# A change to a kernel

A Trainium2 kernel in Tile. Each change is traced through the code before it is run; then its result is given, and at the end why.

## The inputs

From the reference program:

~~~python
D_MODEL = 1024
BATCH = 1
SEQ = 1024
DEPTH = 1
N_META = 16
BLOCK = 128
MIX_WIDTH = D_MODEL
HG_HEADS = 4
HG_DK = 128
HG_DV = (MIX_WIDTH // 2) // HG_HEADS
SB_HEADS = 8
SB_DH = (MIX_WIDTH // 2) // SB_HEADS
HG_KEY = HG_HEADS * HG_DK
HG_VAL = HG_HEADS * HG_DV
SB_W = SB_HEADS * SB_DH
IN_COLS = 2 * HG_KEY + 2 * HG_VAL + 3 * SB_W
D_FF = ((8 * D_MODEL // 3 + 127) // 128) * 128
RMS_EPS = 1e-6
kernel_name = "hymba_hgrn2_stickbreaking_macaron"
_drawn_inputs = setup_inputs
def setup_inputs(seed: int = 0) -> dict:
    key = jax.random.key(seed)
    ks = jax.random.split(key, 16)
    f32 = jnp.float32
    nrm = lambda k, shape, s: jax.random.normal(k, shape, f32) * s
    gain = lambda k, shape: 1.0 + 0.02 * jax.random.normal(k, shape, f32)
    return {
        "x": jax.random.normal(ks[0], (BATCH, SEQ, D_MODEL), f32),
        "meta_tokens": nrm(ks[1], (N_META, D_MODEL), 1.0),
        "ffn1_norm": gain(ks[2], (DEPTH, D_MODEL)),
        "ffn1_w_in": nrm(ks[3], (DEPTH, D_MODEL, 2 * D_FF), D_MODEL ** -0.5),
        "ffn1_w_out": nrm(ks[4], (DEPTH, D_FF, D_MODEL), D_FF ** -0.5),
        "mix_norm": gain(ks[5], (DEPTH, D_MODEL)),
        "w_in": nrm(ks[6], (DEPTH, D_MODEL, IN_COLS), D_MODEL ** -0.5),
        "hgrn_lb_logits": nrm(ks[7], (DEPTH + 1, HG_KEY), 0.5),
        "hgrn_out_norm": gain(ks[8], (DEPTH, HG_VAL)),
        "sb_q_norm": gain(ks[9], (DEPTH, SB_DH)),
        "sb_k_norm": gain(ks[10], (DEPTH, SB_DH)),
        "w_out": nrm(ks[11], (DEPTH, MIX_WIDTH, D_MODEL), MIX_WIDTH ** -0.5),
        "ffn2_norm": gain(ks[12], (DEPTH, D_MODEL)),
        "ffn2_w_in": nrm(ks[13], (DEPTH, D_MODEL, 2 * D_FF), D_MODEL ** -0.5),
        "ffn2_w_out": nrm(ks[14], (DEPTH, D_FF, D_MODEL), D_FF ** -0.5),
    }
def setup_inputs(seed=0):
    import zlib
    import numpy as np
    out = dict(_drawn_inputs(seed))
    spreads = {}
    factors = {'meta_tokens': 3.144,
     'ffn1_norm': 5.987,
     'mix_norm': 3.866,
     'hgrn_lb_logits': 2.742,
     'hgrn_out_norm': 24.694,
     'sb_q_norm': 31.146,
     'sb_k_norm': 29.159,
     'ffn2_norm': 21.654}
    for name, (base, spread) in spreads.items():
        noise = np.random.default_rng([zlib.crc32(name.encode()), seed]).standard_normal(out[name].shape)
        drawn = base * np.exp(spread * noise) if base else spread * noise
        out[name] = __import__('jax').numpy.asarray(drawn.astype(out[name].dtype))
    for name, factor in factors.items():
        out[name] = (out[name] * factor).astype(out[name].dtype)
    return out
~~~

## The kernel

This version passes the check below. Lines that stand in the diff are not repeated here, as marked.

~~~python
# ... lines 1 to 4 stand in the diff
import concourse.tile as tile
from concourse import mybir
from concourse.bass_utils import run_bass_kernel_spmd
F32 = mybir.dt.float32
F32R = mybir.dt.float32r
BF16 = mybir.dt.bfloat16
U8 = mybir.dt.uint8
AF = mybir.ActivationFunctionType
ALU = mybir.AluOpType
PSUM = bass.MemoryType.PSUM
DRAM = bass.MemoryType.DRAM
P = 128
D = 1024
KT = D // P
SEQ = 1024
META = 16
T = META + SEQ
D_FF = 2816
EPS = 1e-6
THIRDS = [(0, 352), (352, 344), (696, 344)]
# ... lines 25 to 30 stand in the diff
        self.a, self.out = ins, out
    def pool(self, name, bufs=1, space=None, ctx=None):
        kw = {} if space is None else {"space": space}
        return (ctx or self.ctx).enter_context(
            self.tc.tile_pool(name=name, bufs=bufs, **kw)
        )
    def column(self, src, n, name):
        t = self.const.tile([P, n], F32, name=name)
        self.nc.sync.dma_start(t, src.rearrange("(k p) -> p k", p=P))
        return t
    def setup(self):
        nc, a = self.nc, self.a
        self.const = c = self.pool("const")
        self.dram = self.pool("scratch", space=DRAM)
        self.ident = c.tile([P, P], F32, name="ident")
        nc.vector.memset(self.ident, 1.0)
        nc.gpsimd.affine_select(
            out=self.ident, in_=self.ident, pattern=[[-1, P]],
            compare_op=ALU.is_equal, fill=0.0, base=0, channel_multiplier=1,
        )
        self.ones_d = c.tile([P, P], F32, name="ones_d")
        nc.vector.memset(self.ones_d, 1.0 / D)
        self.ones_v = c.tile([P, P], F32, name="ones_v")
        nc.vector.memset(self.ones_v, 1.0 / P)
        self.ones_h = c.tile([P, P], F32, name="ones_h")
        nc.vector.memset(self.ones_h, 0.0)
        for h in range(2):
            nc.vector.memset(self.ones_h[64 * h : 64 * h + 64, 64 * h : 64 * h + 64], 1.0 / 64)
        self.ident_b = c.tile([P, P], BF16, name="ident_b")
        nc.vector.tensor_copy(self.ident_b, self.ident)
        self.neg_b = c.tile([P, P], BF16, name="neg_b")
        nc.vector.memset(self.neg_b, 0.0)
        nc.gpsimd.affine_select(
            out=self.neg_b, in_=self.neg_b, pattern=[[-1, P]],
            compare_op=ALU.is_gt, fill=NEG, base=0, channel_multiplier=1,
        )
        self.eps = c.tile([P, 1], F32, name="eps")
        nc.vector.memset(self.eps, EPS)
        self.masks = c.tile([P, len(LEVELS), P], U8, name="masks")
        sd = c.tile([P, P], F32, name="sd")
        for i, n in enumerate(LEVELS):
            nc.vector.memset(sd, 1.0)
            nb = P // (2 * n)
            v = sd.rearrange("s (b r) -> s b r", r=2 * n)
            lo = sd.rearrange("s (b h r) -> s b h r", h=2, r=n)[:, :, 0, :]
            nc.vector.memset(lo, 0.0)
            nc.gpsimd.affine_select(
                out=v, in_=v, pattern=[[-2 * n, nb], [0, 2 * n]],
                compare_op=ALU.is_ge, fill=0.0, base=0, channel_multiplier=1,
            )
            nc.gpsimd.affine_select(
                out=v, in_=v, pattern=[[2 * n, nb], [0, 2 * n]],
                compare_op=ALU.is_gt, fill=0.0, base=n, channel_multiplier=-1,
            )
            nc.vector.tensor_copy(self.masks[:, i, :], sd)
        self.g1 = self.column(a["ffn1_norm"][0], KT, "g1")
        self.gm = self.column(a["mix_norm"][0], KT, "gm")
        self.g2 = self.column(a["ffn2_norm"][0], KT, "g2")
        self.og = self.column(a["hgrn_out_norm"][0], 4, "og")
        self.qg = c.tile([P, 1], F32, name="qg")
        self.kg = c.tile([P, 1], F32, name="kg")
        for h in range(2):
            s = slice(64 * h, 64 * h + 64)
            nc.sync.dma_start(self.qg[s], a["sb_q_norm"].rearrange("a d -> d a"))
            nc.sync.dma_start(self.kg[s], a["sb_k_norm"].rearrange("a d -> d a"))
        self.qg8 = c.tile([P, 1], F32, name="qg8")
        nc.vector.tensor_scalar_mul(self.qg8, self.qg, 1.0 / 8.0)
        l0 = self.column(a["hgrn_lb_logits"][0], 4, "l0")
        l1 = self.column(a["hgrn_lb_logits"][1], 4, "l1")
        mx = c.tile([P, 4], F32, name="mx")
        nc.vector.tensor_max(mx, l0, l1)
        nc.vector.tensor_sub(l0, l0, mx)
        nc.vector.tensor_sub(l1, l1, mx)
        nc.vector.tensor_sub(mx, l0, l1)
        self.lb = c.tile([P, 4], F32, name="lb")
        self.lbc = c.tile([P, 4], F32, name="lbc")
        nc.scalar.activation(self.lb, mx, AF.Sigmoid)
        nc.scalar.activation(self.lbc, mx, AF.Sigmoid, scale=-1.0)
    def weights(self, name, raw, split, ctx):
        self.wp = self.pool(name, ctx=ctx)
        self.raw_bufs, self.w_bufs = raw, split
    def split_w(self, view):
        nc = self.nc
        n = int(np.prod(view.shape[1:]))
        raw = self.wp.tile([P, n], F32, tag="raw", name="raw", bufs=self.raw_bufs)
        if len(view.shape) == 3:
            nc.sync.dma_start(raw.rearrange("p (k f) -> p k f", k=view.shape[1]), view)
        else:
            nc.sync.dma_start(raw, view)
        hi = self.wp.tile([P, n], F32R, tag="wh", name="wh", bufs=self.w_bufs)
        nc.scalar.copy(hi, raw)
        lo = self.wp.tile([P, n], F32R, tag="wl", name="wl", bufs=self.w_bufs)
        nc.vector.tensor_sub(lo, raw, hi.bitcast(F32))
# ... lines 124 to 140 stand in the diff
        acc = pool.tile([P, n], F32, tag="nacc", name="nacc", bufs=2)
        nc.scalar.activation(acc, hT[:, 0, c0 : c0 + n], AF.Square)
        for k in range(1, KT):
            sq = pool.tile([P, n], F32, tag="nsq", name="nsq", bufs=2)
            nc.scalar.activation(sq, hT[:, k, c0 : c0 + n], AF.Square)
            nc.vector.tensor_add(acc, acc, sq)
        ps = pps.tile([P, n], F32, tag=tag, name="nps")
        nc.tensor.matmul(ps, self.ones_d, acc, start=True, stop=True)
        r = pool.tile([P, n], F32, tag="nr", name="nr", bufs=2)
        nc.scalar.activation(r, ps, AF.Sqrt, bias=self.eps)
        nc.vector.reciprocal(r, r)
        for k in range(KT):
            t = pool.tile([P, n], F32, tag="nsq", name="nt", bufs=2)
            nc.vector.scalar_tensor_tensor(
                t, hT[:, k, c0 : c0 + n], gain[:, k : k + 1], r, ALU.mult, ALU.mult
            )
            nc.scalar.copy(xh[:, k, c0 : c0 + n], t)
            nc.gpsimd.tensor_sub(xl[:, k, c0 : c0 + n], t, xh[:, k, c0 : c0 + n].bitcast(F32))
    def ffn(self, hT, xh, xl, w_in, w_out, chunks, act, pin, pout, after_chunk, last_group=4):
        nc = self.nc
        nft = D_FF // P
        groups, f = [], 0
        while f < nft - last_group:
            n = min(2, nft - last_group - f)
            groups.append(list(range(f, f + n)))
            f += n
        groups.append(list(range(f, nft)))
        ring = {}
        def stage_in(ft):
            wg = self.col_tile(w_in, ft * P)
            wu = self.col_tile(w_in, D_FF + ft * P)
            for ci, (c0, n) in enumerate(chunks):
                g = pin.tile([P, n], F32, tag="in", name="g")
                self.product(g, wg, xh, xl, c0, n)
                u = pin.tile([P, n], F32, tag="in", name="u")
                self.product(u, wu, xh, xl, c0, n)
                sg = act.tile([P, n], F32, tag="sg", name="sg", bufs=2)
                nc.scalar.activation(sg, g, AF.Silu)
                nc.vector.tensor_mul(sg, sg, u)
                ah = act.tile([P, n], F32R, tag=f"ah{ci}", name="ah", bufs=self.act_bufs)
                nc.scalar.copy(ah, sg)
                al = act.tile([P, n], F32R, tag=f"al{ci}", name="al", bufs=self.act_bufs)
                nc.gpsimd.tensor_sub(al, sg, ah.bitcast(F32))
                ring[ft, ci] = ah, al
        def stage_out(group, last):
            ws = [self.split_w(w_out[ft * P : (ft + 1) * P, :]) for ft in group]
            for ci, (c0, n) in enumerate(chunks):
                for m in range(KT):
                    s = slice(m * P, (m + 1) * P)
                    o = pout.tile([P, n], F32, tag="out", name="o")
                    for i, ft in enumerate(group):
                        (wh, wl), (ah, al) = ws[i], ring[ft, ci]
                        end = i == len(group) - 1
                        nc.tensor.matmul(o, wh[:, s], ah, start=i == 0, stop=False)
                        nc.tensor.matmul(o, wl[:, s], ah, start=False, stop=False)
                        nc.tensor.matmul(o, wh[:, s], al, start=False, stop=end)
                    h = hT[:, m, c0 : c0 + n]
                    nc.vector.scalar_tensor_tensor(h, o, 0.5, h, ALU.mult, ALU.add)
                if last:
                    after_chunk(c0, n)
        pending = None
        for gi, group in enumerate(groups):
            for j, ft in enumerate(group):
                stage_in(ft)
                if j == 0 and pending is not None:
                    stage_out(pending, False)
                    pending = None
            pending = group
        stage_out(pending, True)
    def load_x(self, hT, pool, pps):
        nc, a = self.nc, self.a
        x, meta = a["x"][0], a["meta_tokens"]
        for c0, n in THIRDS:
            for r0 in range(c0, c0 + n, P):
                m = min(P, c0 + n - r0)
                row = pool.tile([P, D], F32, tag="row", name="row", bufs=2)
                if r0 == 0:
                    nc.sync.dma_start(row[:META], meta)
                    nc.scalar.dma_start(row[META:m], x[: m - META])
                else:
                    nc.sync.dma_start(row[:m], x[r0 - META : r0 - META + m])
                for q in range(2):
                    ps = pps.tile([P, 4, P], F32, tag="out", name="xps")
                    for k in range(4):
                        s = (4 * q + k) * P
                        nc.tensor.transpose(ps[:, k, :m], row[:m, s : s + P], self.ident[:m, :m])
                    dst = hT[:, 4 * q : 4 * q + 4, r0 : r0 + m]
                    if q == 0:
                        nc.scalar.copy(dst, ps[:, :, :m])
                    else:
                        nc.vector.tensor_copy(dst, ps[:, :, :m])
    def store_out(self, hT, pool, pps, c0, n):
        nc = self.nc
        for r0 in range(c0, c0 + n, P):
            for q in range(2):
                row = pool.tile([P, 512], F32, tag="nsq", name="orow", bufs=2)
                ps = pps.tile([P, 4, P], F32, tag="in", name="yps")
                for k in range(4):
                    nc.tensor.transpose(ps[:, k, :], hT[:, 4 * q + k, r0 : r0 + P], self.ident)
                dst = row.rearrange("p (k c) -> p k c", k=4)
                if q == 0:
                    nc.scalar.copy(dst, ps)
                else:
                    nc.vector.tensor_copy(dst, ps)
# ... lines 245 to 255 stand in the diff
        nc.vector.reciprocal(r, r)
        return r
    def project(self, xh, xl, col, chunks, use):
# ... lines 259 to 266 stand in the diff
        nc.tensor.transpose(ps[:META, :], vT[:, :META], self.ident)
        evac(ps, None)
        for q in range(2):
            ps = self.ptr.tile([P, 4, P], F32, tag="tr", name="vps4")
            for j in range(4):
# ... lines 272 to 282 stand in the diff
            nc.scalar.activation(KB[:, s], ps, AF.Sigmoid, scale=-1.0)
            nc.vector.tensor_scalar(
# ... lines 285 to 300 stand in the diff
            if q is None:
                nc.vector.tensor_copy(vm, ps[:META, :])
# ... lines 303 to 308 stand in the diff
                ps = self.pz.tile([P, 4, P], F32, tag="z", name="lvl")
                for j in range(4):
                    c = 4 * half + j
                    nc.tensor.matmul(
                        ps[:, j, :], KB[:, META + c * P : META + (c + 1) * P],
                        QA[:, c * P : (c + 1) * P], start=True, stop=True,
                    )
                if i is None:
                    m = self.ident.unsqueeze(1).broadcast_to([P, 4, P])
                    nc.vector.tensor_mul(attn[half], ps, m)
                else:
                    m = self.masks[:, i, :].unsqueeze(1).broadcast_to([P, 4, P])
# ... lines 321 to 326 stand in the diff
            if n <= 8:
                kb = KB.rearrange("p (b h r) -> p b h r", h=2, r=n)
                tk = tn[:, : T // n].rearrange("p (b h) -> p b h", h=2)
            else:
                kb = KB[:, META:].rearrange("p (b h r) -> p b h r", h=2, r=n)
                tk = tn[:, 1 : 1 + SEQ // n].rearrange("p (b h) -> p b h", h=2)
# ... lines 333 to 340 stand in the diff
            o = 0 if n <= 8 else 1
# ... lines 342 to 347 stand in the diff
        kms = pool.tile([META, P], F32, tag="kms", name="kms")
        nc.vector.tensor_copy(kms, km[:META, :])
        kn = pool.tile([P, 8, P], F32, tag="F", name="kn")
        for q in range(2):
            ps = self.ptr.tile([P, 4, P], F32, tag="tr", name="knp")
            for j in range(4):
# ... lines 354 to 359 stand in the diff
        nc.vector.tensor_copy(S[:, 0, :], ps)
        for q in range(2):
            ps = self.ptr.tile([P, 4, P], F32, tag="tr", name="up")
            js = [j for j in range(4) if 4 * q + j < 7]
            for j in js:
                c = 4 * q + j
                nc.tensor.matmul(ps[:, j, :], kn[:, c, :], vr[:, c, :], start=True, stop=True)
            for j in js:
                c = 4 * q + j
                nc.vector.scalar_tensor_tensor(
# ... lines 370 to 376 stand in the diff
                c = 4 * half + j
                nc.tensor.matmul(
                    ps[:, j, :], S[:, c, :], QA[:, c * P : (c + 1) * P], start=True, stop=False
                )
                nc.tensor.matmul(
# ... lines 382 to 400 stand in the diff
        lo = pool.tile([P, 512], F32R, tag="olo", name="olo", bufs=2)
        nc.scalar.copy(hi, t)
        nc.vector.tensor_sub(lo, t, hi.bitcast(F32))
        s = slice(512 * half, 512 * half + 512)
        nc.sync.dma_start(oD[k, :, 0, s], hi.bitcast(F32))
# ... lines 406 to 429 stand in the diff
            src = ps.unsqueeze(1) if q is None else ps
            hi = pool.tile([P, nj, P], F32R, tag="ohi", name="vhi", bufs=2)
            lo = pool.tile([P, nj, P], F32R, tag="olo", name="vlo", bufs=2)
            nc.scalar.copy(hi[:m], src[:m])
# ... lines 434 to 484 stand in the diff
                n = min(size, nk - s0)
                z = self.pz.tile([P, n], F32, tag="z", name="z")
                last = s0 + n == nk
                nc.tensor.matmul(z, q, ks[0][:, s0 : s0 + n], start=True, stop=False)
                nc.tensor.matmul(z, q, ks[1][:, s0 : s0 + n], start=False, stop=not last)
                if last:
                    nc.tensor.matmul(
                        z[:, n - P :], self.ident_b, self.neg_b, start=False, stop=True
                    )
                nc.scalar.activation(keep[:, s0 : s0 + n], z, AF.Sigmoid, scale=-1.0)
                nc.scalar.activation(sig[:, s0 : s0 + n], z, AF.Sigmoid)
            kv = keep[:, 1 : nk + 1][:, ::-1]
            nc.vector.tensor_tensor_scan(
# ... lines 498 to 504 stand in the diff
                for j, (s0, m) in enumerate(grp):
                    nc.tensor.transpose(ps[:m, j, :], sig[:, s0 : s0 + m], self.ident)
                spans = [(0, 1, META), (1, len(grp), P)] if g0 == 0 else [(0, len(grp), P)]
                for j0, j1, m in spans:
                    d = wh[:m, g0 + j0 : g0 + j1, bi * P : (bi + 1) * P]
                    nc.scalar.copy(d, ps[:m, j0:j1, :])
                    nc.vector.tensor_sub(
                        wl[:m, g0 + j0 : g0 + j1, bi * P : (bi + 1) * P],
                        ps[:m, j0:j1, :], d.bitcast(F32),
                    )
        return wh, wl
    def sb_values(self, acc, v, wt, b0):
        nc = self.nc
        passes = [(0, 0), (1, 0), (0, 1)]
        for j in range(b0 + 3):
            m = META if j == 0 else P
            c = slice(128, 256) if j == b0 + 2 else slice(0, 256)
            for i, (a, b) in enumerate(passes):
                nc.tensor.matmul(
# ... lines 524 to 542 stand in the diff
                self.a["w_out"][0][k0 * P : (k0 + 4) * P, m * P : (m + 1) * P]
                .rearrange("(k p) f -> p k f", p=P)
            )
            ps = self.pproj.tile([P, n], F32, tag="proj", name="wo")
            self.product(ps, w, oT[0], oT[1], 0, n)
            h = hT[:, m, c0 : c0 + n]
            if k0 == 0:
                res = pool.tile([P, 512], F32, tag="res", name="res", bufs=2)
                nc.sync.dma_start(res, hD[m, :, c0 : c0 + n])
# ... lines 552 to 557 stand in the diff
        self.setup()
        hD = self.dram.tile([KT, P, T], F32, name="hD")
        qD = self.dram.tile([4, P, 2, SEQ], F32, name="qD")
        kD = self.dram.tile([4, P, 2, T], F32, name="kD")
        vD = self.dram.tile([4, P, 2, 9, P], F32, name="vD")
        oD = self.dram.tile([8, P, 2, SEQ], F32, name="oD")
        with ExitStack() as c0:
            with ExitStack() as c1:
                px = self.pool("xhat1", ctx=c1)
                xh = px.tile([P, KT, T], F32R, name="xh")
                xl = px.tile([P, KT, T], F32R, name="xl")
                with ExitStack() as c2:
                    self.weights("w1", 3, 5, c2)
                    ph = self.pool("h1", ctx=c2)
                    act = self.pool("act1", ctx=c2)
                    pin = self.pool("pin1", 4, PSUM, c2)
                    pout = self.pool("pout1", 4, PSUM, c2)
                    hT = ph.tile([P, KT, T], F32, name="hT")
                    with ExitStack() as c3:
                        rows = self.pool("rows", ctx=c3)
                        self.load_x(hT, rows, pout)
                    for t0, n in THIRDS:
                        self.norm_chunk(hT, self.g1, xh, xl, t0, n, act, pout, "out")
                    def done(t0, n):
                        for k in range(KT):
                            nc.scalar.dma_start(hD[k, :, t0 : t0 + n], hT[:, k, t0 : t0 + n])
                        self.norm_chunk(hT, self.gm, xh, xl, t0, n, act, pin, "in")
                    self.ffn(hT, xh, xl, a["ffn1_w_in"][0], a["ffn1_w_out"][0], THIRDS, act,
                             pin, pout, done)
                self.pproj = self.pool("pproj", 3, PSUM, c0)
# ... lines 588 to 622 stand in the diff
            xl = px.tile([P, KT, T], F32R, name="xl2")
            act = self.pool("act2", ctx=c1)
            pin = self.pool("pin2", 4, PSUM, c1)
            pout = self.pool("pout2", 4, PSUM, c1)
            for c0, n in HALVES:
                self.norm_chunk(hT, self.g2, xh, xl, c0, n, act, pout, "out")
            self.ffn(hT, xh, xl, a["ffn2_w_in"][0], a["ffn2_w_out"][0], HALVES, act, pin, pout,
                     lambda c0, n: self.store_out(hT, act, pin, c0, n))
NAMES = [
    "x", "meta_tokens", "ffn1_norm", "ffn1_w_in", "ffn1_w_out", "mix_norm", "w_in",
    "hgrn_lb_logits", "hgrn_out_norm", "sb_q_norm", "sb_k_norm", "w_out",
    "ffn2_norm", "ffn2_w_in", "ffn2_w_out",
]
def kernel(**inputs):
    nc = _bacc.Bacc("TRN2", target_bir_lowering=False, num_devices=1)
    arrays = {n: np.ascontiguousarray(inputs[n]) for n in NAMES}
    ins = {
        n: nc.dram_tensor(
            f"in_{n}_dram", v.shape, mybir.dt.from_np(v.dtype), kind="ExternalInput"
        ).ap()
        for n, v in arrays.items()
    }
    out = nc.dram_tensor("out_0_dram", (1, SEQ, D), F32, kind="ExternalOutput").ap()
    with tile.TileContext(nc) as tc, ExitStack() as ctx:
        Block(tc, ctx, ins, out).run()
    res = run_bass_kernel_spmd(nc, [{f"in_{n}_dram": v for n, v in arrays.items()}], core_ids=[0])
    return res.results[0]["out_0_dram"]
~~~

## The check

Each version is built for the chip and then run in the instruction-level simulator with its race detector on. The run must end, and the outputs must be finite and agree with the reference within bounds. A version can fail by a data race, a semaphore race, a deadlock, NaN or inf, wrong values, a read of memory that it has not written, or a refusal by the build. The simulator fills memory that was never written with NaN and refuses most reads of bytes that still belong to an earlier tile. Tile gives a tile its slot at its first write; tiles of one tag take their slots in the order in which the code first writes them, while other ready work may be reordered; a deadlock over slots is found when the kernel is built.

## Change 1, to the kernel above

~~~diff
--- before.py
+++ after.py
@@ -1,4 +1,5 @@
 from contextlib import ExitStack
+from itertools import chain
 import numpy as np
 import concourse.bacc as _bacc
 import concourse.bass as bass
@@ -25,6 +26,9 @@
 HALVES = [(META, 512), (META + 512, 512)]
 LEVELS = [1, 2, 4, 8, 16, 32, 64]
 NEG = -1e30
+def drain(gen):
+    for _ in gen:
+        pass
 class Block:
     def __init__(self, tc, ctx, ins, out):
         self.tc, self.nc, self.ctx = tc, tc.nc, ctx
@@ -124,17 +128,17 @@
         return hi, lo
     def col_tile(self, w, col):
         return self.split_w(w[:, col : col + P].rearrange("(k p) f -> p k f", p=P))
-    def product(self, ps, w, xh, xl, c0, n, stop=True, start=True):
+    def product(self, ps, w, xh, xl, c0, n, ks=None):
         nc = self.nc
         wh, wl = w
         nk = xh.shape[1]
-        for k in range(nk):
+        for k in ks or range(nk):
             s = slice(k * P, (k + 1) * P)
             xs = xh[:, k, c0 : c0 + n]
-            nc.tensor.matmul(ps, wh[:, s], xs, start=start and k == 0, stop=False)
+            nc.tensor.matmul(ps, wh[:, s], xs, start=k == 0, stop=False)
             nc.tensor.matmul(ps, wl[:, s], xs, start=False, stop=False)
             nc.tensor.matmul(
-                ps, wh[:, s], xl[:, k, c0 : c0 + n], start=False, stop=stop and k == nk - 1
+                ps, wh[:, s], xl[:, k, c0 : c0 + n], start=False, stop=k == nk - 1
             )
     def norm_chunk(self, hT, gain, xh, xl, c0, n, pool, pps, tag):
         nc = self.nc
@@ -245,11 +249,13 @@
                 nc.sync.dma_start(
                     self.out[0, r0 - META : r0 - META + P, 512 * q : 512 * q + 512], row
                 )
-    def rstd(self, pool, pps, tag, src, ones, n):
-        nc = self.nc
+    def square(self, pool, src, n):
         sq = pool.tile([P, n], F32, tag="rsq", name="rsq", bufs=2)
-        nc.scalar.activation(sq, src, AF.Square)
-        ps = pps.tile([P, n], F32, tag=tag, name="rps")
+        self.nc.scalar.activation(sq, src, AF.Square)
+        return sq
+    def rstd(self, pool, sq, ones, n):
+        nc = self.nc
+        ps = self.pz.tile([P, n], F32, tag="z", name="rps")
         nc.tensor.matmul(ps, ones, sq, start=True, stop=True)
         r = pool.tile([P, n], F32, tag="rr", name="rr", bufs=2)
         nc.scalar.activation(r, ps, AF.Sqrt, bias=self.eps)
@@ -259,8 +265,12 @@
         w = self.col_tile(self.a["w_in"][0], col)
         for ci, (c0, n) in enumerate(chunks):
             ps = self.pproj.tile([P, n], F32, tag="proj", name="proj")
-            self.product(ps, w, xh, xl, c0, n)
+            for part in range(2):
+                self.product(ps, w, xh, xl, c0, n, range(4 * part, 4 * part + 4))
+                if part == 0:
+                    yield
             use(ps, ci, c0, n)
+            yield
     def natural(self, vT, evac):
         nc = self.nc
         ps = self.ptr.tile([P, P], F32, tag="tr", name="vps")
@@ -272,11 +282,13 @@
                 s = META + (4 * q + j) * P
                 nc.tensor.transpose(ps[:, j, :], vT[:, s : s + P], self.ident)
             evac(ps, q)
-    def hgrn_head(self, h, xh, xl, pool, oD):
+    def hgrn_project(self, h, xh, xl, pool):
         nc = self.nc
         QA = pool.tile([P, SEQ], F32, tag="QA", name="QA")
         KB = pool.tile([P, T], F32, tag="KB", name="KB")
         F = pool.tile([P, T], F32, tag="F", name="F")
+        vT = pool.tile([P, T], F32, tag="vT", name="vT")
+        self.hg = QA, KB, F, vT
         def use_f(ps, ci, c0, n):
             s = slice(c0, c0 + n)
             nc.scalar.activation(F[:, s], ps, AF.Sigmoid)
@@ -285,16 +297,18 @@
                 F[:, s], F[:, s], self.lbc[:, h : h + 1], self.lb[:, h : h + 1], ALU.mult, ALU.add
             )
             nc.vector.tensor_scalar_mul(KB[:, s], KB[:, s], self.lbc[:, h : h + 1])
-        self.project(xh, xl, 512 + P * h, THIRDS, use_f)
         def use_q(ps, ci, c0, n):
             t = QA[:, c0 - META : c0 - META + n]
             nc.scalar.activation(t, ps, AF.Sigmoid)
             nc.vector.tensor_mul(t, t, ps)
-        self.project(xh, xl, P * h, HALVES, use_q)
-        vT = pool.tile([P, T], F32, tag="vT", name="vT")
         def use_v(ps, ci, c0, n):
             nc.scalar.copy(vT[:, c0 : c0 + n], ps)
-        self.project(xh, xl, 1024 + P * h, THIRDS, use_v)
+        yield from self.project(xh, xl, 1024 + P * h, THIRDS, use_v)
+        yield from self.project(xh, xl, 512 + P * h, THIRDS, use_f)
+        yield from self.project(xh, xl, P * h, HALVES, use_q)
+    def hgrn_attend(self, h, pool):
+        nc = self.nc
+        QA, KB, F, vT = self.hg
         vm = pool.tile([META, P], F32, tag="vm", name="vm")
         vr = pool.tile([P, 8, P], F32, tag="vr", name="vr")
         def evac_v(ps, q):
@@ -303,6 +317,7 @@
             else:
                 nc.scalar.copy(vr[:, 4 * q : 4 * q + 4, :], ps)
         self.natural(vT, evac_v)
+        yield
         attn = [pool.tile([P, 4, P], F32, tag=f"attn{i}", name="attn") for i in range(2)]
         def level(i):
             for half in range(2):
@@ -321,6 +336,7 @@
                     nc.vector.copy_predicated(attn[half], m, ps)
         level(None)
         nc.gpsimd.tensor_mul(QA, QA, F[:, META:])
+        yield
         tn = F
         for i, n in enumerate(LEVELS):
             level(i)
@@ -333,8 +349,10 @@
             nb = kb.shape[1]
             qa = QA.rearrange("p (b h r) -> p b h r", h=2, r=n)
             nq = qa.shape[1]
-            tq = tk[:, nb - nq :, 0:1].broadcast_to([P, nq, n])
-            nc.gpsimd.tensor_mul(qa[:, :, 1, :], qa[:, :, 1, :], tq)
+            nc.gpsimd.tensor_mul(
+                qa[:, :, 1, :], qa[:, :, 1, :],
+                tk[:, nb - nq :, 0:1].broadcast_to([P, nq, n]),
+            )
             nc.vector.tensor_mul(
                 kb[:, :, 0, :], kb[:, :, 0, :], tk[:, :, 1:2].broadcast_to([P, nb, n])
             )
@@ -342,6 +360,7 @@
             nt = pool.tile([P, nb + o], F32, tag=f"T{n}", name="Tn")
             nc.vector.tensor_mul(nt[:, o : o + nb], tk[:, :, 0], tk[:, :, 1])
             tn = nt
+            yield
         dec = tn
         km = self.ptr.tile([P, P], F32, tag="tr", name="km")
         nc.tensor.transpose(km[:META, :], KB[:, :META], self.ident)
@@ -354,6 +373,7 @@
                 s = META + (4 * q + j) * P
                 nc.tensor.transpose(ps[:, j, :], KB[:, s : s + P], self.ident)
             nc.scalar.copy(kn[:, 4 * q : 4 * q + 4, :], ps)
+        yield
         S = pool.tile([P, 8, P], F32, tag="vT", name="S")
         ps = self.ptr.tile([P, P], F32, tag="tr", name="s0")
         nc.tensor.matmul(ps, kms, vm, start=True, stop=True)
@@ -370,7 +390,8 @@
                     S[:, c + 1, :], S[:, c, :], dec[:, 1 + c : 2 + c], ps[:, j, :],
                     ALU.mult, ALU.add,
                 )
-        on = []
+        yield
+        self.on = []
         for half in range(2):
             ps = self.po.tile([P, 4, P], F32, tag="o", name="op")
             for j in range(4):
@@ -382,19 +403,25 @@
                     ps[:, j, :], vr[:, c, :], attn[half][:, j, :], start=False, stop=True
                 )
             ps = ps.rearrange("p j t -> p (j t)")
-            r = self.rstd(pool, self.pz, "z", ps, self.ones_v, 512)
+            sq = self.square(pool, ps, 512)
+            yield
+            r = self.rstd(pool, sq, self.ones_v, 512)
             o = pool.tile([P, 512], F32, tag=f"on{half}", name="on")
             nc.vector.scalar_tensor_tensor(
                 o, ps, self.og[:, h : h + 1], r, ALU.mult, ALU.mult
             )
-            on.append(o)
+            self.on.append(o)
+        yield
+    def hgrn_gate(self, h, xh, xl, pool, oD):
+        nc = self.nc
+        on = self.on
         def use_g(ps, ci, c0, n):
             t = pool.tile([P, 512], F32, tag="rsq", name="gt", bufs=2)
             nc.scalar.activation(t, ps, AF.Sigmoid)
             nc.vector.tensor_mul(t, t, ps)
             nc.gpsimd.tensor_mul(t, t, on[ci])
             self.put_o(oD, h, ci, t, pool)
-        self.project(xh, xl, 1536 + P * h, HALVES, use_g)
+        yield from self.project(xh, xl, 1536 + P * h, HALVES, use_g)
     def put_o(self, oD, k, half, t, pool):
         nc = self.nc
         hi = pool.tile([P, 512], F32R, tag="ohi", name="ohi", bufs=2)
@@ -406,24 +433,25 @@
         nc.sync.dma_start(oD[k, :, 1, s], lo.bitcast(F32))
     def sb_project(self, p, xh, xl, pool, qD, kD, vD):
         nc = self.nc
+        late = []
         def use(gain, dst, off):
             def f(ps, ci, c0, n):
-                r = self.rstd(pool, self.pz, "z", ps, self.ones_h, n)
-                nc.vector.scalar_tensor_tensor(r, ps, gain, r, ALU.mult, ALU.mult)
-                hi = pool.tile([P, n], F32R, tag="ohi", name="qhi", bufs=2)
-                lo = pool.tile([P, n], F32R, tag="olo", name="qlo", bufs=2)
-                nc.scalar.copy(hi, r)
-                nc.gpsimd.tensor_sub(lo, r, hi.bitcast(F32))
-                s = slice(c0 - off, c0 - off + n)
-                nc.sync.dma_start(dst[p, :, 0, s], hi.bitcast(F32))
-                nc.sync.dma_start(dst[p, :, 1, s], lo.bitcast(F32))
+                sq = self.square(pool, ps, n)
+                def rest():
+                    r = self.rstd(pool, sq, self.ones_h, n)
+                    nc.vector.scalar_tensor_tensor(r, ps, gain, r, ALU.mult, ALU.mult)
+                    hi = pool.tile([P, n], F32R, tag="ohi", name="qhi", bufs=2)
+                    lo = pool.tile([P, n], F32R, tag="olo", name="qlo", bufs=2)
+                    nc.scalar.copy(hi, r)
+                    nc.gpsimd.tensor_sub(lo, r, hi.bitcast(F32))
+                    s = slice(c0 - off, c0 - off + n)
+                    nc.sync.dma_start(dst[p, :, 0, s], hi.bitcast(F32))
+                    nc.sync.dma_start(dst[p, :, 1, s], lo.bitcast(F32))
+                late.append(rest)
             return f
-        self.project(xh, xl, 2048 + P * p, HALVES, use(self.qg8, qD, META))
-        self.project(xh, xl, 2560 + P * p, THIRDS, use(self.kg, kD, 0))
-        vT = pool.tile([P, T], F32, tag="vT", name="vT")
+        vT = pool.tile([P, T], F32, tag="vTs", name="vTs")
         def use_v(ps, ci, c0, n):
             nc.scalar.copy(vT[:, c0 : c0 + n], ps)
-        self.project(xh, xl, 3072 + P * p, THIRDS, use_v)
         def evac_v(ps, q):
             m = META if q is None else P
             j0, nj = (0, 1) if q is None else (1 + 4 * q, 4)
@@ -434,51 +462,79 @@
             nc.vector.tensor_sub(lo[:m], src[:m], hi[:m].bitcast(F32))
             nc.sync.dma_start(vD[p, :m, 0, j0 : j0 + nj, :], hi[:m].bitcast(F32))
             nc.sync.dma_start(vD[p, :m, 1, j0 : j0 + nj, :], lo[:m].bitcast(F32))
+        def gens():
+            yield from self.project(xh, xl, 2048 + P * p, HALVES, use(self.qg8, qD, META))
+            yield from self.project(xh, xl, 2560 + P * p, THIRDS, use(self.kg, kD, 0))
+            yield from self.project(xh, xl, 3072 + P * p, THIRDS, use_v)
+        for _ in gens():
+            todo, late[:] = late[:], []
+            yield
+            for f in todo:
+                f()
+        for f in late:
+            f()
         self.natural(vT, evac_v)
-    def sb_attend(self, p, half, pool, qD, kD, vD, oD):
-        nc = self.nc
-        blocks = range(4 * half, 4 * half + 4)
-        nk = META + P * (4 * half + 4)
-        t0 = 512 * half
-        nv = 1 + 4 * half + 4
-        v = []
-        for i, nm in enumerate("hl"):
-            vt = pool.tile([P, nv, P], F32R, tag="v" + nm, name="v" + nm, bufs=self.v_bufs)
-            nc.sync.dma_start(vt.bitcast(F32)[:, 1:nv, :], vD[p, :, i, 1:nv, :])
-            nc.sync.dma_start(vt.bitcast(F32)[:META, 0, :], vD[p, :META, i, 0, :])
-            v.append(vt)
-        ot = pool.tile([P, 512], F32, tag="ot", name="ot", bufs=2)
-        for hh in range(2):
+        yield
+    def sb_attend(self, half, pool, qD, kD, vD, oD, pairs, fetch):
+        nc = self.nc
+        first = 4 * half
+        nk = META + P * (first + 4)
+        nv = 1 + first + 4
+        def load_v(p):
+            v = []
+            for i, nm in enumerate("hl"):
+                vt = fetch.tile([P, nv, P], F32R, tag="v" + nm, name="v" + nm, bufs=self.v_bufs)
+                nc.sync.dma_start(vt.bitcast(F32)[:, 1:nv, :], vD[p, :, i, 1:nv, :])
+                nc.sync.dma_start(vt.bitcast(F32)[:META, 0, :], vD[p, :META, i, 0, :])
+                v.append(vt)
+            return v
+        def load_qk(p, hh):
             rows = slice(64 * hh, 64 * hh + 64)
-            qs = pool.tile([P, 512], F32R, tag="qs", name="qs", bufs=self.k_bufs)
+            qs = fetch.tile([P, 512], F32R, tag="qs", name="qs", bufs=self.k_bufs)
             ks = [
-                pool.tile([P, nk], F32R, tag=f"ks{i}", name="ks", bufs=self.k_bufs)
+                fetch.tile([P, nk], F32R, tag=f"ks{i}", name="ks", bufs=self.k_bufs)
                 for i in range(2)
             ]
             for i in range(2):
                 part = slice(64 * i, 64 * i + 64)
-                nc.sync.dma_start(qs.bitcast(F32)[part], qD[p, rows, i, t0 : t0 + 512])
+                nc.sync.dma_start(qs.bitcast(F32)[part], qD[p, rows, i, 512 * half : 512 * half + 512])
                 for j in range(2):
                     nc.sync.dma_start(ks[j].bitcast(F32)[part, :nk], kD[p, rows, j, :nk])
-            for b0 in (blocks[0], blocks[2]):
-                wt = self.sb_weights(pool, qs, ks, b0, b0 - blocks[0], nk)
+            return qs, ks
+        jobs = [(p, hh, bq) for p in pairs for hh in range(2) for bq in (0, 2)]
+        state = {}
+        for i in range(len(jobs) + 1):
+            if i < len(jobs):
+                p, hh, bq = jobs[i]
+                if hh == 0 and bq == 0:
+                    state["v", p] = load_v(p)
+                    state["o", p] = pool.tile([P, 512], F32, tag="ot", name="ot", bufs=2)
+                if bq == 0:
+                    state["qk", p, hh] = load_qk(p, hh)
+                qs, ks = state["qk", p, hh]
+                state["w", i] = self.sb_scores(pool, qs, ks, first + bq, bq, nk)
+                yield
+            if i > 0:
+                p, hh, bq = jobs[i - 1]
+                wt = self.sb_flip(pool, state.pop(("w", i - 1)), first + bq, nk)
+                yield
                 acc = self.po.tile([P, 256], F32, tag="o", name="oacc")
-                self.sb_values(acc, v, wt, b0)
-                nc.scalar.copy(ot[rows, (b0 - blocks[0]) * P :][:, :256], acc[rows, :])
-        self.put_o(oD, 4 + p, half, ot, pool)
-    def sb_weights(self, pool, qs, ks, b0, bq, nkm):
-        nc = self.nc
-        nj = 1 + nkm // P
-        wh = pool.tile([P, nj, 256], F32R, tag="wth", name="wth", bufs=self.wt_bufs)
-        wl = pool.tile([P, nj, 256], F32R, tag="wtl", name="wtl", bufs=self.wt_bufs)
+                self.sb_values(acc, state["v", p], wt, first + bq)
+                rows = slice(64 * hh, 64 * hh + 64)
+                nc.scalar.copy(state["o", p][rows, bq * P : bq * P + 256], acc[rows, :])
+                if hh == 1 and bq == 2:
+                    self.put_o(oD, 4 + p, half, state["o", p], pool)
+                yield
+    def sb_scores(self, pool, qs, ks, b0, bq, nkm):
+        nc = self.nc
+        out = []
         for bi in range(2):
-            b = b0 + bi
-            nk = META + P * (b + 1)
-            np_ = -(-nk // 512)
-            size = -(-nk // np_)
+            nk = META + P * (b0 + bi + 1)
+            pieces = -(-nk // 512)
+            size = -(-nk // pieces)
             size += size % 2
-            keep = pool.tile([P, nkm + 1], F32, tag="keep", name="keep", bufs=self.s_bufs)
-            sig = pool.tile([P, nkm], F32, tag="sig", name="sig", bufs=self.s_bufs)
+            keep = pool.tile([P, nkm + 1], F32, tag="keep", name="keep", bufs=2)
+            sig = pool.tile([P, nkm], F32, tag="sig", name="sig", bufs=4)
             nc.gpsimd.memset(keep[:, nk : nk + 1], 1.0)
             q = qs[:, (bq + bi) * P : (bq + bi + 1) * P]
             for s0 in range(0, nk, size):
@@ -498,7 +554,15 @@
                 out=kv, data0=kv, data1=kv, initial=1.0, op0=ALU.mult, op1=ALU.bypass
             )
             nc.gpsimd.tensor_mul(sig[:, :nk], sig[:, :nk], keep[:, 1 : nk + 1])
-            jobs = [(0, META)] + [(META + P * j, P) for j in range(b + 1)]
+            out.append(sig)
+        return out
+    def sb_flip(self, pool, sigs, b0, nkm):
+        nc = self.nc
+        nj = 1 + nkm // P
+        wh = pool.tile([P, nj, 256], F32R, tag="wth", name="wth", bufs=self.wt_bufs)
+        wl = pool.tile([P, nj, 256], F32R, tag="wtl", name="wtl", bufs=self.wt_bufs)
+        for bi, sig in enumerate(sigs):
+            jobs = [(0, META)] + [(META + P * j, P) for j in range(b0 + bi + 1)]
             for g0 in range(0, len(jobs), 4):
                 grp = jobs[g0 : g0 + 4]
                 ps = self.ptr.tile([P, 4, P], F32, tag="tr", name="tr")
@@ -524,19 +588,16 @@
                     acc[:, c], v[a][:m, j, :], wt[b][:m, j, c],
                     start=j == 0 and i == 0, stop=j == b0 + 2 and i == 2,
                 )
-    def load_o(self, oD, k0, half, pool):
+    def mix_out(self, k0, half, oD, hD, hT, pool):
+        nc = self.nc
         oT = []
         for i in range(2):
             t = pool.tile([P, 4, 512], F32R, tag=f"oT{i}", name="oT")
-            self.nc.sync.dma_start(
+            nc.sync.dma_start(
                 t.bitcast(F32),
                 oD[k0 : k0 + 4, :, i, 512 * half : 512 * half + 512].rearrange("k p t -> p k t"),
             )
             oT.append(t)
-        return oT
-    def mix_out(self, k0, half, oD, hD, hT, pool):
-        nc = self.nc
-        oT = self.load_o(oD, k0, half, pool)
         c0, n = HALVES[half]
         for m in range(KT):
             w = self.split_w(
@@ -552,6 +613,16 @@
                 nc.vector.tensor_add(h, ps, res)
             else:
                 nc.vector.tensor_add(h, ps, h)
+            yield
+    def weave(self, main, fill, ratio):
+        due = 0.0
+        for _ in main:
+            due += ratio
+            while due >= 1.0:
+                if next(fill, self) is self:
+                    due = -1e9
+                due -= 1.0
+        return fill
     def run(self):
         nc, tc, a = self.nc, self.tc, self.a
         self.act_bufs, self.wt_bufs = 4, 2
@@ -588,35 +659,38 @@
                 self.pz = self.pool("pz", 2, PSUM, c0)
                 self.ptr = self.pool("ptr", 2, PSUM, c0)
                 self.po = self.pool("po", 1, PSUM, c0)
-                self.weights("wm", 3, 3, c1)
+                self.weights("wm", 2, 3, c1)
                 mix = self.pool("mix", ctx=c1)
                 att = self.pool("att0", ctx=c1)
-                self.v_bufs, self.k_bufs, self.s_bufs, self.wt_bufs = 1, 2, 3, 1
-                for i in range(4):
-                    self.sb_project(i, xh, xl, mix, qD, kD, vD)
-                    self.hgrn_head(i, xh, xl, mix, oD)
-                    with tc.high_priority(offset=1500):
-                        self.sb_attend(i, 0, att, qD, kD, vD, oD)
+                self.v_bufs, self.k_bufs, self.wt_bufs = 1, 2, 1
+                with tc.manual_schedule(engines={nc.tensor.engine}):
+                    drain(self.hgrn_project(0, xh, xl, mix))
+                    for i in range(4):
+                        fill = self.sb_project(i, xh, xl, mix, qD, kD, vD)
+                        self.weave(self.hgrn_attend(i, mix), fill, 1.3)
+                        drain(fill)
+                        fill = self.hgrn_gate(i, xh, xl, mix, oD)
+                        if i < 3:
+                            fill = chain(fill, self.hgrn_project(i + 1, xh, xl, mix))
+                        self.weave(self.sb_attend(0, att, qD, kD, vD, oD, [i], att), fill, 1.5)
+                        drain(fill)
+            ph = self.pool("h2")
+            hT = ph.tile([P, KT, T], F32, name="hT2")
             with ExitStack() as c1:
+                fetch = self.pool("fetch", ctx=c1)
                 att = self.pool("att1", ctx=c1)
-                ph = self.pool("h2", ctx=c1)
-                hT = ph.tile([P, KT, T], F32, name="hT2")
                 self.weights("wo", 3, 4, c1)
                 mix = self.pool("mix2", ctx=c1)
-                self.v_bufs, self.k_bufs, self.s_bufs, self.wt_bufs = 1, 2, 3, 2
-                for p in range(4):
-                    with tc.high_priority(offset=6000):
-                        self.sb_attend(p, 1, att, qD, kD, vD, oD)
-                    if p < 3:
-                        self.mix_out(*[(0, 0), (0, 1), (4, 0)][p], oD, hD, hT, mix)
-                self.mix_out(4, 1, oD, hD, hT, mix)
-                for k in range(KT):
-                    nc.sync.dma_start(hD[k, :, META:], hT[:, k, META:])
+                self.v_bufs, self.k_bufs, self.wt_bufs = 1, 2, 2
+                with tc.manual_schedule(engines={nc.tensor.engine}):
+                    fill = chain(*[self.mix_out(k0, half, oD, hD, hT, mix)
+                                   for k0, half in ((0, 0), (0, 1), (4, 0))])
+                    self.weave(
+                        self.sb_attend(1, att, qD, kD, vD, oD, range(4), fetch), fill, 0.5
+                    )
+                    drain(fill)
+                    drain(self.mix_out(4, 1, oD, hD, hT, mix))
         with ExitStack() as c1:
-            ph = self.pool("h3", ctx=c1)
-            hT = ph.tile([P, KT, T], F32, name="hT3")
-            for k in range(KT):
-                nc.sync.dma_start(hT[:, k, META:], hD[k, :, META:])
             self.weights("w2", 3, 5, c1)
             px = self.pool("xhat2", ctx=c1)
             xh = px.tile([P, KT, T], F32R, name="xh2")
~~~

### Trace

1. The hunks in order:
- `drain` and an import of `chain` are added.
- `product` takes `ks`. `start` and `stop` follow `k`.
- `rstd` splits into `square` (tag `rsq`) and `rstd` (fixed on `self.pz`, tag `z`).
- `project` becomes a generator with a yield in mid-group.
- `hgrn_head` splits into `hgrn_project`, `hgrn_attend` and `hgrn_gate`, joined by `self.hg` and `self.on`. The projection order becomes v, f, q.
- `sb_project` defers its normalisation through `late`. Its `vT` moves to tag `vTs`.
- `sb_attend` becomes a pipeline over `jobs`, with `sb_scores` and `sb_flip`. `sig` gets 4 slots and `keep` 2.
- `mix_out` absorbs `load_o` and yields. `weave` is new.
- `run` fixes the TensorE order with `tc.manual_schedule`, drops `raw` from 3 to 2, moves `h2` to the outer context, adds `fetch`, and drops the `hD` round trip with `h3`.

2. `product` with `range(0, 4)` then `range(4, 8)`: a range of four is truthy, so `ks or range(nk)` keeps it. `start=k == 0` fires only at k=0 of part 0, and `stop` only at k=7. In `mix_out`, `oT[0]` is [P, 4, 512], so nk=4 and `stop` falls at k=3. Does other TensorE work between the halves disturb the open group? The Trainium skill says a first matmul clears the written bits of its own bank and quadrants only. PSUM tiles are padded to a bank: `proj` 3, `z` 2, `tr` 2, `o` 1, eight in all. The interposed work lands in other banks, so the group survives.

3. Is every generator run? The three `hgrn_*` parts and `sb_project` use `yield from`, or `for _ in gens()`. `run` drains `hgrn_project(0)`, then `fill` after each `weave`. The last `mix_out(4, 1, ...)` is drained too. In `weave`, exhaustion sets `due` to -1e9, so the loop ends. Both callers of `rstd` pass `(pool, sq, ones, n)`. No body is left unexecuted.

4. Names across the split. `self.hg` is set at the first step of `hgrn_project(i+1)`, which runs in the second weave, after `hgrn_attend(i)` has finished. `self.on` is read at the first step of `hgrn_gate(i)`, also after that attend, and is replaced only in attend i+1, after the drain. Both hold the right head.

5. Tags `vT` and `F` in `mix`, one slot each. Tag `vT` goes vT0, S0, vT1. S0 is last read by the `op` matmuls of attend 0, which precede vT1's first write. Tag `F` goes F0, kn0, F1. F0's readers are the QA multiply and level 0, before kn0; kn0's are the update matmuls. `sb_project` runs between pieces of `hgrn_attend`, and its own v copy sits under `vTs`, so it never queues behind S0. No cycle here.

6. Tag `rsq`, two slots, with TensorE in fixed order. `use` makes sqA; the wrapper takes `todo=[A]`, yields, and on resumption calls `rest` for A before stepping into the next chunk. So `sb_project` has at most one square outstanding. `hgrn_attend` has one across its yield. Worst sequence: sqA, hgrn sq0, rest A (its `rps` matmul frees A's slot), sqB, then rstd of sq0, then sq1 in sq0's slot. The peak is two. For `proj`, chunk A's PSUM tile is held until `rest`, leaving two of three. `late` is empty at the end, because `project` yields after every `use` and the wrapper then takes `late` into `todo`.

7. `po` has one slot. `op` half 0 is held over a yield, while the fill uses only `proj`, `z` and `tr`. Half 1's matmuls come after `o` reads half 0. `acc` in `sb_attend` is copied before the next `acc`. Fine.

8. `sig`: scores of job i write two, while flip of job i-1 still reads two, so four are live. Scores of i+1 come after flip i-1 and reuse those two. `keep` ends in the same `sb_scores` call, so two slots suffice. `wth` with one slot in phase one: flip i follows values i-1 in code.

9. `sb_attend` in phase two, `range(4)`, `v_bufs` = 1. At i=4, `load_v(1)` is issued before job 3's `sb_values` reads `state["v", 0]`. Does the load block TensorE? The new v needs v0's slot, freed by values of job 3. TensorE's order there is scores 4, flip 3, values 3. Scores 4 need `load_qk(1, 0)`, issued after `load_v(1)` on the same sync engine. Its `qs`/`ks` slot is that of (0, 0), free since scores 1. Only TensorE's order is manual. The v load is not ready without a slot, and other ready work may go ahead of it, so the `qk` loads proceed, then scores 4, flip 3 and values 3, then v1. Values 4 are the first v1 reader. The chain has no cycle.

10. Coverage in `sb_flip`, b0=0: bi=0 writes jobs 0..1, bi=1 writes 0..2. `sb_values` at j=b0+2 uses `slice(128, 256)`, so the unwritten left half is not read. At b0=6: 8 and 9 jobs, nj=1+1040//128=9. Row 0 uses META partitions only. `ot` gets columns 0..255 and 256..511 for both row halves before `put_o`.

11. DRAM order. `qD`, `kD`, `vD` of pair i are traced and drained before `sb_attend` of pair i. `mix_out` (0,0), (0,1), (4,0) read rows finished in phase one; (4,1) comes after all phase-two `put_o`. `hT2` receives the k0=0 sum for every m before the k0=4 add. Columns 0..15 of `hT2` stay unwritten, but `HALVES` starts at 16, for both norm and store.

12. Space, phase one, bytes per partition: const 4384, xhat1 66560, wm 2·4096+6·4096=32768, mix about 54704 including `vTs` 4160, att0 about 52928. Total about 211344, against about 208 KiB. The change itself is +4160-4096+2112-2144, that is 32. It fits by some 1.5 KB. Final phase: 4384+33280+53248+66560+49152=206624, which fits. Phase two is near 185 KB.

13. `h2` outlives the c0 PSUM pools opened before it. The existing code already closes xhat1 in c1 while the later-opened `pproj` in c0 stays open, so SBUF and PSUM pools need not nest together. Within SBUF, c1 is closed before `h2` opens.

14. Weighing: the riskiest new access is the one-slot v load issued ahead of the previous pair's last read. Separate tags for `qs`/`ks`, and a sync engine that is not in manual order, close it. The SBUF margin is thin but positive. Nothing found fails, so a pass is expected, with slot deadlock as the main residue.

Verdict before the run: it passes the check (chance of passing: 78 in 100).

### Result

The version passed the check.

## Why change 1 passed

A near version deadlocked:

~~~text
DeadlockException: Deadlock detected!
Tile sig_11517 (needed by I-11523, InstActivation from kernel.py::551) is waiting for a slot of tag 'sig' (without tag= or offset=, a tile's tag is its name) of pool 'att1' (bufs=3); all of that tag's slots are held by sig_11469, sig_11485, sig_11501.
Tile z_11529 (needed by I-11530, InstMatmult from kernel.py::544) is waiting for a slot of tag 'z' (without tag= or offset=, a tile's tag is its name) of pool 'pz' (bufs=2); all of that tag's slots are held by z_11519, z_11524.
[cut]
~~~

From that version to this one:

~~~diff
--- before.py
+++ after.py
@@ -534,6 +534,6 @@
             size = -(-nk // pieces)
             size += size % 2
-            keep = pool.tile([P, nkm + 1], F32, tag="keep", name="keep", bufs=self.s_bufs)
-            sig = pool.tile([P, nkm], F32, tag="sig", name="sig", bufs=self.s_bufs)
+            keep = pool.tile([P, nkm + 1], F32, tag="keep", name="keep", bufs=2)
+            sig = pool.tile([P, nkm], F32, tag="sig", name="sig", bufs=4)
             nc.gpsimd.memset(keep[:, nk : nk + 1], 1.0)
             q = qs[:, (bq + bi) * P : (bq + bi + 1) * P]
@@ -663,5 +663,5 @@
                 mix = self.pool("mix", ctx=c1)
                 att = self.pool("att0", ctx=c1)
-                self.v_bufs, self.k_bufs, self.s_bufs, self.wt_bufs = 1, 2, 3, 1
+                self.v_bufs, self.k_bufs, self.wt_bufs = 1, 2, 1
                 with tc.manual_schedule(engines={nc.tensor.engine}):
                     drain(self.hgrn_project(0, xh, xl, mix))
@@ -682,5 +682,5 @@
                 self.weights("wo", 3, 4, c1)
                 mix = self.pool("mix2", ctx=c1)
-                self.v_bufs, self.k_bufs, self.s_bufs, self.wt_bufs = 1, 2, 3, 2
+                self.v_bufs, self.k_bufs, self.wt_bufs = 1, 2, 2
                 with tc.manual_schedule(engines={nc.tensor.engine}):
                     fill = chain(*[self.mix_out(k0, half, oD, hD, hT, mix)
~~~

The weakest place is tag `sig`. In `sb_attend`, trip i runs `sb_scores` of job i, which makes two `sig` tiles, and only then `sb_flip` of job i-1, which reads that job's two. Four tiles are live, and `sig = pool.tile([P, nkm], F32, tag="sig", name="sig", bufs=4)` holds exactly four. `keep` is last read inside `sb_scores`, by the multiply into `sig`, so two slots are enough.

The near version gave both tags `bufs=self.s_bufs`, set to 3 for `att1`. Its message shows the cycle: `sig_11517` waits while `sig_11469`, `sig_11485` and `sig_11501` hold the slots, likely two of the previous job and the first of this one. The activation that would write `sig_11517` cannot run, so `z_11519` and `z_11524`, whose last reader is an activation into that tile, keep their slots and the matmult needing `z_11529` gets no `z` slot. TensorE's order is fixed by `tc.manual_schedule`, so the transposes of `sb_flip` that would free a `sig` slot stand behind that matmult.

The message names `att1`: there a block with nk = 1040 takes three pieces against two `z` slots. The deciding rule, a tile's slot held until its last reader under a fixed TensorE order, comes from the code and the message.

On a chip. No chip run of this version is shown, and a pass in the simulator leaves that open.

The trace in hindsight. The forecast was right, and step 8 decided it: it counted two `sig` tiles from job i and two from job i-1, four in all, against four slots, and saw that `keep` ends within one call. The near version's run confirms that count, since three slots deadlocked. Step 14 named the one-slot v load of step 9 as the riskiest access; the pass settles that doubt for the build, as it does the thin SBUF margin of step 12. Step 9 leaned on how Tile reorders loads that are not on TensorE. The totals 211344 and 206624 add up as stated. One detail is false: step 3 says that all three `hgrn_*` parts use `yield from`, but `hgrn_attend` has only plain `yield`s; `weave` runs it to its end, so the conclusion of step 3 stands.

To carry over. When a loop is software-pipelined under a fixed TensorE order, count for each tag the tiles written by the next stage before the previous stage's last read, and compare with `bufs`, counting PSUM slots that back up behind a stalled write too.
